# A change to a kernel

A Trainium2 kernel in Tile. Each change is traced through the code before it is run; then its result is given, and at the end why.

## The inputs

From the reference program:

~~~python
D_MODEL = 1024
BATCH = 1
SEQ = 1024
DEPTH = 1
N_HEADS = 8
HEAD_DIM = 64
V_DIM = 2 * HEAD_DIM
ATTN_QK = N_HEADS * 2 * HEAD_DIM
ATTN_V = N_HEADS * V_DIM
Q_BLOCK = 128
POOL_WINDOWS = (2, 4, 8, 16)
N_POOL_GROUPS = len(POOL_WINDOWS)
POOL_GROUP_IN = 128
POOL_IN = N_POOL_GROUPS * POOL_GROUP_IN
POOL_GROUP_OUT = D_MODEL // N_POOL_GROUPS
N_BRANCHES = 2
IN_COLS = 2 * ATTN_QK + ATTN_V + POOL_IN + N_BRANCHES * D_MODEL
D_FF = -(-8 * D_MODEL // (3 * 256)) * 256
ALPHA = (2 * DEPTH) ** 0.25
BETA = (8 * DEPTH) ** -0.25
LN_EPS = 1e-5
RMS_EPS = 1e-5
N_MOD = 6
kernel_name = "hybrid_diffattn_multipool_deepnorm_block"
_first_inputs = setup_inputs
_drawn_inputs = setup_inputs
def setup_inputs(seed: int = 0) -> dict:
    key = jax.random.key(seed)
    ks = jax.random.split(key, 20)
    n = jax.random.normal
    f32 = jnp.float32
    L, D = DEPTH, D_MODEL
    return {
        "x": n(ks[0], (BATCH, SEQ, D), f32),
        "c": n(ks[1], (BATCH, D), f32),
        "w_ada": n(ks[2], (L, D, N_MOD * D), f32) * (0.5 * D ** -0.5),
        "b_ada": n(ks[3], (L, N_MOD * D), f32) * 0.01,
        "w_in": n(ks[4], (L, D, IN_COLS), f32) * D ** -0.5,
        "lambda_q1": n(ks[5], (L, HEAD_DIM), f32) * 0.1,
        "lambda_k1": n(ks[6], (L, HEAD_DIM), f32) * 0.1,
        "lambda_q2": n(ks[7], (L, HEAD_DIM), f32) * 0.1,
        "lambda_k2": n(ks[8], (L, HEAD_DIM), f32) * 0.1,
        "sub_g": 1.0 + 0.02 * n(ks[9], (L, V_DIM), f32),
        "w_pool": n(ks[10], (L, N_POOL_GROUPS, POOL_GROUP_IN, POOL_GROUP_OUT), f32) * POOL_GROUP_IN ** -0.5,
        "pool_scale": 1.0 + 0.1 * n(ks[11], (L, D), f32),
        "w_out": n(ks[12], (L, D, D), f32) * (BETA * D ** -0.5),
        "ln1_g": 1.0 + 0.02 * n(ks[13], (L, D), f32),
        "ln1_b": 0.02 * n(ks[14], (L, D), f32),
        "w_ffn_in": n(ks[15], (L, D, 2 * D_FF), f32) * D ** -0.5,
        "w_ffn_out": n(ks[16], (L, D_FF, D), f32) * (BETA * D_FF ** -0.5),
        "ln2_g": 1.0 + 0.02 * n(ks[17], (L, D), f32),
        "ln2_b": 0.02 * n(ks[18], (L, D), f32),
    }
def setup_inputs(seed=0):
    import zlib
    import numpy as np
    out = dict(_first_inputs(seed))
    spreads = {}
    factors = {'b_ada': 8.0,
     'lambda_q1': 200.0,
     'lambda_k1': 8.0,
     'lambda_q2': 8.0,
     'lambda_k2': 8.0,
     'sub_g': 46.866,
     'pool_scale': 24.286,
     'ln1_g': 21.752,
     'ln1_b': 21.79,
     'ln2_g': 24.916,
     'ln2_b': 24.381,
     'w_ffn_in': 4.001,
     'w_ffn_out': 3.888}
    for name, (base, spread) in spreads.items():
        noise = np.random.default_rng([zlib.crc32(name.encode()), seed]).standard_normal(out[name].shape)
        drawn = base * np.exp(spread * noise) if base else spread * noise
        out[name] = __import__('jax').numpy.asarray(drawn.astype(out[name].dtype))
    for name, factor in factors.items():
        out[name] = (out[name] * factor).astype(out[name].dtype)
    return out
def setup_inputs(seed=0):
    import zlib
    import numpy as np
    out = dict(_drawn_inputs(seed))
    spreads = {}
    factors = {'sub_g': 2.883, 'ln1_b': 2.696, 'ln2_g': 2.98, 'ln2_b': 2.963}
    for name, (base, spread) in spreads.items():
        noise = np.random.default_rng([zlib.crc32(name.encode()), seed]).standard_normal(out[name].shape)
        drawn = base * np.exp(spread * noise) if base else spread * noise
        out[name] = __import__('jax').numpy.asarray(drawn.astype(out[name].dtype))
    for name, factor in factors.items():
        out[name] = (out[name] * factor).astype(out[name].dtype)
    return out
~~~

## The kernel

This version passes the check below. Parts that the changes do not touch are left out, as marked.

~~~python
import math
from contextlib import ExitStack
import concourse.bass as bass
import concourse.tile as tile
from concourse import mybir
from concourse.masks import make_identity
from concourse._compat import with_exitstack
F32 = mybir.dt.float32
F32R = mybir.dt.float32r
F16 = mybir.dt.float16
I32 = mybir.dt.int32
AF = mybir.ActivationFunctionType
ALU = mybir.AluOpType
PSUM = bass.MemoryType.PSUM
DRAM = bass.MemoryType.DRAM
P = 128
S = 1024
D = 1024
KT = D // P
NH = 8
DH = 64
DFF = 2816
NF = DFF // P
HF = 512
ALPHA = 2.0 ** 0.25
EPS = 1e-5
LAMBDA_INIT = 0.8 - 0.6 * math.exp(0.0)
OSH = 2.0 ** -44
LAM_MAX = 1e26
# ... lines 30 to 36 left out
):
# ... lines 38 to 45 left out
    const = ctx.enter_context(tc.tile_pool(name="const", bufs=1))
    small = ctx.enter_context(tc.tile_pool(name="small", bufs=3))
    big = ctx.enter_context(tc.tile_pool(name="big", bufs=1, reuse_waits="tile"))
    wp = ctx.enter_context(tc.tile_pool(name="wp", bufs=2, reuse_waits="tile"))
    pp = ctx.enter_context(tc.tile_pool(name="pp", bufs=1, space=PSUM))
    dram = ctx.enter_context(tc.tile_pool(name="dram", bufs=1, space=DRAM))
    def ps_s(nm):
        return pp.tile([P, 1024], F32, tag="s", bufs=2, name=nm)
    def ps_g(nm):
        return pp.tile([P, HF], F32, tag="x", bufs=4, name=nm)
    def ps_tr(nm):
        return pp.tile([P, 4, P], F32, tag="x", bufs=4, name=nm)
    ps_av = ps_g
    mixD = dram.tile([2, D, S], F32, tag="mixD", name="mixD")
    poolD = dram.tile([D, S], F32, tag="poolD", name="poolD")
    x1D = dram.tile([S, D], F32, tag="x1D", name="x1D")
    woD = dram.tile([D, D], F32, tag="woD", name="woD")
    midD = dram.tile([2, NF, P, HF], F32, tag="midD", name="midD")
    ident = const.tile([P, P], F32, name="ident")
    make_identity(nc, ident)
    ones = const.tile([P, P], F32, name="ones")
    nc.vector.memset(ones, 1.0)
    table = const.tile([P, 1920], F16, name="table")
    cols = const.tile([P, 57], F32, name="cols")
    cact = const.tile([P, KT], F32, name="cact")
    modc = const.tile([P, 48], F32, name="modc")
    psc = const.tile([P, KT], F32, name="psc")
    subc = const.tile([P, 1], F32, name="subc")
    nlam = const.tile([P, 1], F32, name="nlam")
    mhalf = const.tile([P, 4], F32, name="mhalf")
    nc.gpsimd.memset(mhalf, -0.5)
    def rsqrt(y, v, n, nm):
        nc.gpsimd.tensor_tensor(y, v, mhalf[:, 0:n], op=ALU.pow)
    def split(hi, lo, src, eng=None):
        nc.scalar.copy(hi, src)
        (eng or nc.vector).tensor_tensor(lo, src, hi.bitcast(F32), op=ALU.subtract)
    def mm3(ps, lh, ll, rh, rl, start, stop, skip=False):
        nc.tensor.matmul(ps, lh, rh, start=start, stop=False, skip_group_check=skip)
        nc.tensor.matmul(ps, lh, rl, start=False, stop=False, skip_group_check=skip)
        nc.tensor.matmul(ps, ll, rh, start=False, stop=stop, skip_group_check=skip)
    def load_raw(src, nm):
        raw = wp.tile([P, KT, P], F32, tag="raw", bufs=3, name=nm)
        nc.sync.dma_start(raw, src)
        return raw
    def wprep(src, nm, pool=None, pre="w", bufs=2, eng=None):
        raw = load_raw(src, nm + "_r")
        pool = pool or wp
        hi = pool.tile([P, KT, P], F32R, tag=pre + "hi", bufs=bufs, name=nm + "_h")
        lo = pool.tile([P, KT, P], F32R, tag=pre + "lo", bufs=bufs, name=nm + "_l")
        split(hi, lo, raw, eng)
        return hi, lo
    def wcols(w, c0):
        return w[:, c0:c0 + P].rearrange("(k p) c -> p k c", p=P)
    hT_h = big.tile([P, KT, S], F32R, tag="A", name="hT_h")
    hT_l = big.tile([P, KT, S], F32R, tag="B", name="hT_l")
    def proj(w, hf, nm):
        ps = ps_g(nm)
        hi, lo = w
        for k in range(KT):
            mm3(ps, hi[:, k, :], lo[:, k, :],
                hT_h[:, k, hf * HF:(hf + 1) * HF], hT_l[:, k, hf * HF:(hf + 1) * HF],
                k == 0, k == KT - 1)
        return ps
    def ln_stats(src, mv, nm):
        st = small.tile([P, 2, 6], F32, tag="bst", name=nm)
        for i in range(2):
            nc.vector.bn_stats(st[:, i, :], src[:, i * HF:(i + 1) * HF])
        nc.vector.bn_aggr(mv, st)
    def rstd_of(mv, n, nm):
        v = small.tile([P, n], F32, tag="rv%d" % n, name=nm + "_v")
        y = small.tile([P, n], F32, tag="ry%d" % n, bufs=4, name=nm + "_y")
        nc.gpsimd.tensor_scalar(v, mv, EPS, None, op0=ALU.add)
        rsqrt(y, v, n, nm)
        return y
    def norm(dst, src, nm):
        m = small.tile([P, 2], F32, tag="nmv", name=nm + "mv")
        ln_stats(src, m, nm + "st")
        r = rstd_of(m[:, 1:2], 1, nm + "rs")
        nc.vector.tensor_scalar(dst, src, m[:, 0:1], r, op0=ALU.subtract, op1=ALU.mult)
    def norm_affine(z, g, b, nm):
        m = small.tile([P, 2], F32, tag="nmv", name=nm + "mv")
        ln_stats(z, m, nm + "st")
        r = rstd_of(m[:, 1:2], 1, nm + "rs")
        nc.vector.scalar_tensor_tensor(z, z, m[:, 0:1], g, op0=ALU.subtract, op1=ALU.mult)
        nc.vector.scalar_tensor_tensor(z, z, r, b, op0=ALU.mult, op1=ALU.add)
    def finish(t, z, g, b):
        norm_affine(z, g, b, "n1_%d" % t)
        nc.sync.dma_start(x1D[t * P:(t + 1) * P, :], z)
    acc_tiles = {}
    def ada_step(j, k, pool):
        raw = wp.tile([P, D], F32, tag="raw", bufs=3, name="ada_%d_%d" % (j, k))
        nc.sync.dma_start(raw, wada[k * P:(k + 1) * P, j * D:(j + 1) * D])
        if k == 0:
            acc_tiles[j] = pool.tile([P, D], F32, tag="acc", bufs=1, name="acc%d" % j)
            nc.vector.tensor_scalar(acc_tiles[j], raw, cact[:, 0:1], None, op0=ALU.mult)
        else:
            nc.vector.scalar_tensor_tensor(acc_tiles[j], raw, cact[:, k:k + 1], acc_tiles[j],
                                           op0=ALU.mult, op1=ALU.add)
    def ada_fin(j):
        ps = ps_av("adaps%d" % j)
        for k in range(KT):
            nc.tensor.matmul(ps[:, k:k + 1], acc_tiles[j][:, k * P:(k + 1) * P], ones[:, 0:1],
                             start=True, stop=True)
        nc.vector.tensor_tensor(modc[:, j * KT:(j + 1) * KT], ps[:, 0:KT],
                                cols[:, j * KT:(j + 1) * KT], op=ALU.add)
        if j == 4:
            nc.vector.tensor_scalar(modc[:, j * KT:(j + 1) * KT], modc[:, j * KT:(j + 1) * KT],
                                    1.0, None, op0=ALU.add)
    def bcast_cols(ps, colv, n):
        for i in range(n):
            nc.tensor.matmul(ps[:, i * P:(i + 1) * P], colv[:, i:i + 1].to_broadcast((P, P)), ident,
                             start=True, stop=True, is_transpose=True)
    def bcast_row2(dst, j, banks):
        for i in range(2):
            bcast_cols(banks[i], modc[:, j * KT + 4 * i:j * KT + 4 * i + 4], 4)
            nc.scalar.copy(dst[:, i * HF:(i + 1) * HF], banks[i])
    def bcast_row(dst, j):
        for i in range(2):
            ps = ps_g("bps%d_%d" % (j, i))
            bcast_cols(ps, modc[:, j * KT + 4 * i:j * KT + 4 * i + 4], 4)
            nc.scalar.copy(dst[:, i * HF:(i + 1) * HF], ps)
    batch = [("u", 3, 3072 + 3 * P), ("u", 2, 3072 + 2 * P), ("q", 0, 0)]
    wb = {}
    with tc.tile_pool(name="pre", bufs=1, reuse_waits="tile") as pre:
        stage = pre.tile([P, P], F32, name="stage")
        stc = pre.tile([KT, P], F32, name="stc")
# ... lines 172 to 176 left out
        def ada_load(g):
            for nm, c0 in (("sc", D), ("sh", 0)):
                raw = pre.tile([P, KT, 256], F32, tag="x", bufs=6, name="r%s%d" % (nm, g))
                nc.sync.dma_start(raw, wada[:, c0 + g * 256:c0 + (g + 1) * 256].rearrange("(k p) c -> p k c", p=P))
                ada[nm, g] = raw
        xt = []
        for i in range(4):
            t = pre.tile([P, 2, D], F32, tag="x", bufs=6, name="x%d" % i)
# ... lines 185 to 190 left out
        ctanh = pre.tile([P, KT], F32, name="ctanh")
# ... lines 192 to 194 left out
        nT = pre.tile([P, KT, S], F32, name="nT")
        mv = [pre.tile([P, 2, 2], F32, tag="mv", bufs=4, name="mv%d" % b) for b in range(4)]
        rs = {}
        def x_stats(b):
            for i in range(2):
                ln_stats(xt[2 * b + i], mv[b][:, i, :], "xs%d" % (2 * b + i))
            rs[b] = rstd_of(mv[b][:, :, 1], 2, "rsx%d" % b)
        def x_norm(b):
            for i in range(2):
                ti = 2 * b + i
                nc.vector.tensor_scalar(xt[ti], xt[ti], mv[b][:, i, 0:1], rs[b][:, i:i + 1],
                                        op0=ALU.subtract, op1=ALU.mult)
                ps = ps_s("xtr%d" % ti).rearrange("p (a b) -> p a b", b=P)
                for k in range(KT):
                    nc.tensor.matmul(ps[:, k, :], xt[ti][:, k * P:(k + 1) * P], ident,
                                     start=True, stop=True, is_transpose=True)
                nc.scalar.copy(nT[:, :, ti * P:(ti + 1) * P], ps)
        accs, rows, psms = {}, {}, {}
        def ada_gemv(g, nms=("sc", "sh")):
            for nm in nms:
                accs[nm, g] = pre.tile([P, 256], F32, tag="a" + nm, bufs=2, name="a%s%d" % (nm, g))
            for kk in range(KT):
                for nm in nms:
                    raw, a = ada[nm, g], accs[nm, g]
                    if kk == 0:
                        nc.vector.tensor_scalar(a, raw[:, 0, :], cact[:, 0:1], None, op0=ALU.mult)
                    else:
                        nc.vector.scalar_tensor_tensor(a, raw[:, kk, :], cact[:, kk:kk + 1], a,
                                                       op0=ALU.mult, op1=ALU.add)
        def ada_gemv_pe(g, nm):
            ps = ps_g("gps%d" % g)
            for k in range(KT):
                nc.tensor.matmul(ps[0:1, 0:256], cact[:, k:k + 1], ada[nm, g][:, k, :],
                                 start=k == 0, stop=k == KT - 1)
            rows[nm, g] = pre.tile([1, 256], F32, tag="row", bufs=2, name="row%d" % g)
            nc.scalar.copy(rows[nm, g], ps[0:1, 0:256])
        def ada_cols(g, nms=("sc", "sh")):
            if g not in psms:
                psms[g] = ps_g("psm%d" % g)
            for nm in nms:
                for q in range(2):
                    o = psms[g][:, 2 * (nm == "sh") + q:2 * (nm == "sh") + q + 1]
                    qs = slice(q * P, (q + 1) * P)
                    if (nm, g) in rows:
                        nc.tensor.matmul(o, rows[nm, g][:, qs], ident[0:1, 0:1],
                                         start=True, stop=True, is_transpose=True)
                    else:
                        nc.tensor.matmul(o, accs[nm, g][:, qs], ones[:, 0:1], start=True, stop=True)
        def ada_h(g):
            psm = psms[g]
            ks = slice(2 * g, 2 * g + 2)
            kt_ = slice(KT + 2 * g, KT + 2 * g + 2)
            nc.vector.scalar_tensor_tensor(modc[:, kt_], psm[:, 0:2], 1.0, cols[:, kt_], op0=ALU.add, op1=ALU.add)
            nc.vector.tensor_tensor(modc[:, ks], psm[:, 2:4], cols[:, ks], op=ALU.add)
        def h_tile(k, eng=None):
            hfp = pre.tile([P, S], F32, tag="hf", bufs=2, name="hf%d" % k)
            nc.scalar.activation(hfp, nT[:, k, :], AF.Identity, bias=modc[:, k:k + 1],
                                 scale=modc[:, KT + k:KT + k + 1])
            split(hT_h[:, k, :], hT_l[:, k, :], hfp, eng)
        pb = {("u", 3): ps_s("pbu3"), ("u", 2): ps_s("pbu2")}
        pq = []
        def batch_mm(g0, n0=0, n1=6, step=1):
            if not pq:
                pq.extend((ps_g("pbq0"), ps_g("pbq1")))
            for k, (nm, g, _) in [(k, b) for k in (2 * g0, 2 * g0 + 1) for b in batch][n0:n1:step]:
                for hf in range(2):
                    cs = slice(hf * HF, (hf + 1) * HF)
                    ps = pq[hf] if nm == "q" else pb[nm, g][:, cs]
                    mm3(ps, wb[nm, g][0][:, k, :], wb[nm, g][1][:, k, :],
                        hT_h[:, k, cs], hT_l[:, k, cs], k == 0, k == KT - 1)
        def new_w(tag, nm, pool=wp, bufs=2):
            return pool.tile([P, KT, P], F32R, tag=tag, bufs=bufs, name=nm)
        def batch_w(n, raw):
            nm, gg, _ = batch[n]
            wb[nm, gg] = tuple(new_w(tg, "wb%d%s" % (n, tg), *((wp, 2) if n < 2 else (pre, 1))) for tg in ("whi", "wlo"))
            nc.scalar.copy(wb[nm, gg][0], raw)
        def batch_lo(n, raw):
            hi, lo = wb[batch[n][0:2]]
            nc.gpsimd.tensor_tensor(lo, raw, hi.bitcast(F32), op=ALU.subtract)
        def distances(i):
            it = pre.tile([P, 960], I32, tag="hf", bufs=2, name="it%d" % i)
            tf = pre.tile([P, 960], F32, tag="hf", bufs=2, name="tf%d" % i)
            nc.gpsimd.iota(it, pattern=[[-1, 960]], base=896 - 960 * i, channel_multiplier=1)
            nc.gpsimd.tensor_copy(tf, it)
            return tf
        def distances_end(i, tf):
            nc.vector.scalar_tensor_tensor(table[:, i * 960:(i + 1) * 960], tf, -1.0, tf,
                                           op0=ALU.mult, op1=ALU.min)
# ... lines 283 to 346 left out
        lamv = pre.tile([P, 4, DH], F32, name="lamv")
# ... lines 348 to 352 left out
        lp = pre.tile([P, 2, DH], F32, name="lp")
        l4 = lamv.rearrange("p (a b) d -> p a b d", b=2)
        nc.vector.tensor_tensor(lp, l4[:, :, 0, :], l4[:, :, 1, :], op=ALU.mult)
        le = pre.tile([P, 2], F32, name="le")
# ... lines 357 to 361 left out
    vec, pol = nc.vector.tensor_tensor, nc.gpsimd.tensor_tensor
    zs, s1_, s2_, n2_, pt_, hf_ = {}, {}, {}, {}, {}, {}
    def stats_of(src, nm):
        st = small.tile([P, 2, 6], F32, tag="bst", name=nm + "st")
        for i in range(2):
            nc.vector.bn_stats(st[:, i, :], src[:, i * HF:(i + 1) * HF])
        return stats_end(st, nm)
    def stats_end(st, nm):
        m = small.tile([P, 2], F32, tag="smv", bufs=8, name=nm + "mv")
        r = small.tile([P, 1], F32, tag="srs", bufs=8, name=nm + "rs")
        nc.vector.bn_aggr(m, st)
        nc.gpsimd.tensor_scalar(r, m[:, 1:2], EPS, None, op0=ALU.add)
        rsqrt(r, r, 1, nm)
        return m, r
    def affine(z, st, g, b):
        m, r = st
        nc.vector.scalar_tensor_tensor(z, z, m[:, 0:1], g, op0=ALU.subtract, op1=ALU.mult)
        nc.vector.scalar_tensor_tensor(z, z, r, b, op0=ALU.mult, op1=ALU.add)
    tcol = lambda t: slice((t % 4) * P, (t % 4 + 1) * P)
    def turn(t, n2):
        pt = []
        if t == 7:
            p8 = ps_s("m2_7t")
            pt = [p8[:, k * P:(k + 1) * P] for k in range(KT)]
        else:
            for q in range(2):
                p4 = ps_tr("m2_%dt%d" % (t, q))
                pt += [p4[:, i, :] for i in range(4)]
        for k in range(KT):
            nc.tensor.matmul(pt[k], n2[:, k * P:(k + 1) * P], ident, start=True, stop=True, is_transpose=True)
        return pt
    def modulate(dst, pt):
        for k in range(KT):
            nc.scalar.activation(dst[:, k, :], pt[k], AF.Identity,
                                 bias=modc[:, 24 + k:25 + k], scale=modc[:, 32 + k:33 + k])
    def S2(t):
        s2_[t] = stats_of(zs[t], "m2_%d" % t)
    def N(t):
        n2_[t] = zs[t] if t < 4 else cp.tile([P, D], F32, tag="n2", bufs=2, name="m2_%dn" % t)
        m, r = s2_[t]
        nc.vector.tensor_scalar(n2_[t], zs[t], m[:, 0:1], r, op0=ALU.subtract, op1=ALU.mult)
    def T(t):
        pt_[t] = turn(t, n2_[t])
    def M(t):
        hf_[t] = hr[:, :, tcol(t)] if t > 3 else zs[t].rearrange("p (a b) -> p a b", b=P)
        modulate(hf_[t], pt_[t])
    with ExitStack() as ctx2:
        at1 = ctx2.enter_context(tc.tile_pool(name="at1", bufs=1, reuse_waits="tile"))
        kd, qd, vt, gate = {}, {}, {}, {}
        def evac_q(h, hf, ps):
            sc = 2.0 ** (h - 2)
            for m in range(2):
                r = slice(m * DH, (m + 1) * DH)
                o = slice((1 - m) * DH, (2 - m) * DH)
                t = at1.tile([P, 2, HF], F32R, tag="qd%d" % m, bufs=3, name="q%d_%d_%d" % (h, hf, m))
                nc.scalar.mul(t[r, 0, :], ps[r, :], sc)
                nc.vector.scalar_tensor_tensor(t[r, 1, :], ps[r, :], sc, t[r, 0, :].bitcast(F32),
                                               op0=ALU.mult, op1=ALU.subtract)
                nc.sync.dma_start(t[o].bitcast(F32), t[r].bitcast(F32))
                qd[h, hf, m] = t
        def evac_k(h, hf, ps):
            cs = slice(hf * HF, (hf + 1) * HF)
            for m in range(2):
                if hf == 0:
                    kd[h, m] = at1.tile([P, S], F32R, tag="kd%d" % m, bufs=2, name="k%d_%d" % (h, m))
                t = kd[h, m]
                r = slice(m * DH, (m + 1) * DH)
                o = slice((1 - m) * DH, (2 - m) * DH)
                nc.scalar.copy(t[r, cs], ps[r, :])
                nc.vector.tensor_tensor(t[o, cs], ps[r, :], t[r, cs].bitcast(F32), op=ALU.subtract)
        def evac_v(h, hf, ps):
            if hf == 0:
                vt[h] = (at1.tile([P, KT, P], F32R, tag="vh", name="vh%d" % h),
                         at1.tile([P, KT, P], F32R, tag="vl", name="vl%d" % h))
            vT = at1.tile([P, HF], F32, tag="vT", name="vT%d_%d" % (h, hf))
            nc.scalar.copy(vT, ps)
            pt = ps_g("vtr%d_%d" % (h, hf))
            for i in range(4):
                nc.tensor.matmul(pt[:, i * P:(i + 1) * P], vT[:, i * P:(i + 1) * P], ident,
                                 start=True, stop=True, is_transpose=True)
            ks = slice(4 * hf, 4 * hf + 4)
            split(vt[h][0][:, ks, :], vt[h][1][:, ks, :], pt.rearrange("p (a b) -> p a b", b=P))
        pool_on_right = tc.tile_pool(name="pl", bufs=1, side="right", reuse_waits="tile")
        with pool_on_right as pl:
            u, pc = {}, {}
            def u_evac(g, srcs):
                u[g] = pl.tile([P, S + 16], F32, tag="u", bufs=3, name="u%d" % g)
                nc.vector.memset(u[g][:, 0:8], 0.0)
                nc.vector.memset(u[g][:, S + 8:S + 16], 0.0)
                for hf in range(2):
                    nc.scalar.copy(u[g][:, 8 + hf * HF:8 + (hf + 1) * HF], srcs[hf])
            def window(g):
                hw = 1 << g
                ug = u[g]
                cur = pl.tile([P, S + 16], F32, tag="wa", name="wa%d" % g)
# ... lines 457 to 459 left out
                for lev in range(g):
                    nxt = pl.tile([P, S + 16], F32, tag="wb" if lev % 2 == 0 else "wa", name="w%d_%d" % (g, lev))
# ... lines 462 to 467 left out
                ed = small.tile([P, 16], F32, tag="ed", bufs=2, name="ed%d" % g)
# ... lines 469 to 476 left out
                ph = pl.tile([P, S], F32R, tag="ph", name="ph%d" % g)
                pll = pl.tile([P, S], F32R, tag="pl", name="pl%d" % g)
# ... lines 479 to 481 left out
            def wpool(g):
                wr = pl.tile([P, 256], F32, tag="wr", name="wr%d" % g)
                nc.sync.dma_start(wr, w_pool[0, g])
                wh = pl.tile([P, 256], F32R, tag="wh", name="wph%d" % g)
                wl = pl.tile([P, 256], F32R, tag="wl", name="wpl%d" % g)
                split(wh, wl, wr)
                wpl[g] = (wh, wl)
            def pool_mm(g):
                wh, wl = wpl[g]
                ph, pll = pc[g]
                for m in range(2):
                    mi = 2 * g + m
                    for hf in range(2):
# ... lines 495 to 498 left out
                        po_ = pl.tile([P, HF], F32, tag="po", bufs=3, name="po%d_%d" % (mi, hf))
# ... lines 500 to 526 left out
        at = ctx2.enter_context(tc.tile_pool(name="at2", bufs=1, reuse_waits="tile"))
        def evac_gate(which, h, hf, ps):
            if hf == 0:
                gate[which, h] = at.tile([P, S], F32, tag="gate%s" % which, name="g%s%d" % (which, h))
            nc.scalar.activation(gate[which, h][:, hf * HF:(hf + 1) * HF], ps, AF.Tanh, scale=0.5)
        def scores(h, j, zt):
# ... lines 533 to 535 left out
            for m in range(2):
# ... lines 537 to 544 left out
                t = at.tile([P, S], F32, tag="s%d" % m, bufs=2, name="e%d_%d_%d" % (h, j, m))
                nm = small.tile([P, 1], F32, tag="nm", bufs=6, name="nm%d_%d_%d" % (h, j, m))
# ... lines 547 to 551 left out
            c1 = small.tile([P, 1], F32, tag="c1", bufs=4, name="c1_%d_%d" % (h, j))
# ... lines 553 to 556 left out
        def transposes(h, j, a, aT):
            js = slice((j % 2) * P, (j % 2 + 1) * P)
            for q in range(2):
                pt = ps_tr("at%d_%d_%d" % (h, j, q))
                for i in range(4):
                    kt = 4 * q + i
                    nc.tensor.matmul(pt[:, i, :], a[:, kt * P:(kt + 1) * P], ident,
                                     start=True, stop=True, is_transpose=True)
                split(aT[0][:, 4 * q:4 * q + 4, js], aT[1][:, 4 * q:4 * q + 4, js], pt)
        def av(h, g, aT, o_sb, sq):
            ps = ps_av("av%d_%d" % (h, g))
            vh, vl = vt[h]
            for k in range(KT):
                mm3(ps[:, 0:256], vh[:, k, :], vl[:, k, :], aT[0][:, k, :], aT[1][:, k, :],
                    k == 0, k == KT - 1)
            gs = slice((g % 2) * 256, (g % 2 + 1) * 256)
            nc.scalar.copy(o_sb[:, gs], ps[:, 0:256])
            nc.scalar.activation(sq[:, gs], ps[:, 0:256], AF.Square, scale=OSH)
        def rms(h, hf, sq, zt):
# ... lines 576 to 580 left out
            ms = small.tile([P, 4], F32, tag="ms", name=nm + "s")
            nc.scalar.copy(ms, ps[:, 0:4])
            zz = small.tile([P, 4], F32, tag="zz", name=nm + "z")
            v = small.tile([P, 4], F32, tag="zv", name=nm + "v")
            mk = small.tile([P, 4], F32, tag="zm", name=nm + "m")
            f = small.tile([P, 4], F32, tag="zf", name=nm + "f")
# ... lines 587 to 598 left out
        def mix(h, hf, o_sb, f):
            cs = slice(hf * HF, (hf + 1) * HF)
            nm = "mx%d_%d" % (h, hf)
            pt = at.tile([P, HF], F32, tag="pt", bufs=1, name=nm + "p")
# ... lines 603 to 609 left out
            if h == NH - 1 and hf == 1:
                mh = at.tile([P, KT, 256], F32R, tag="aTh", name=nm + "h")
                mh = mh.rearrange("p a b -> p (a b)")[:, 0:S].rearrange("p (a b) -> p a b", a=2)
            else:
                mh = at.tile([P, 2, HF], F32R, tag="mh", name=nm + "h")
# ... lines 615 to 622 left out
        def prep(key, c0):
            if key[1] < NH and key not in wts:
                wts[key] = wprep(wcols(win, c0), "w%s%d" % key)
        def run(key, hf, ev):
            if key[1] < NH:
                ev(key[1], hf, proj(wts[key], hf, "p%s%d_%d" % (key + (hf,))))
# ... lines 629 to 631 left out
        def wo_scale(k):
            if k == 0:
                ypart["g1r"] = at.tile([P, D], F32, tag="acc", name="g1r")
                bcast_row(ypart["g1r"], 2)
            ks = slice(k * P, (k + 1) * P)
            raw = wp.tile([P, D], F32, tag="raw", bufs=3, name="wos%d" % k)
            nc.sync.dma_start(raw, wo[ks, :])
            nc.gpsimd.tensor_tensor(raw, raw, ypart["g1r"], op=ALU.mult)
            nc.sync.dma_start(woD[ks, :], raw)
        def wo_prep(k):
            if k == 0:
                ypart["w"] = (big.tile([P, KT, D], F32R, tag="A", name="wo_h"),
                              big.tile([P, KT, D], F32R, tag="B", name="wo_l"))
            raw = wp.tile([P, D], F32, tag="raw", bufs=3, name="wor%d" % k)
            nc.sync.dma_start(raw, woD[k * P:(k + 1) * P, :])
            split(ypart["w"][0][:, k, :], ypart["w"][1][:, k, :], raw, nc.gpsimd)
        def out_load(t, mt):
            ts_ = slice(t * P, (t + 1) * P)
            nk = KT - 1 if t < 6 else KT
            for a in range(2):
                nc.sync.dma_start(mt[a][:, 0:nk, :].bitcast(F32),
                                  mixD[a, 0:nk * P, ts_].rearrange("(k p) s -> p k s", p=P))
        def out_mm(t, mt, ps=None, hfs=(0, 1)):
            ps = ps_s("y%d" % t) if ps is None else ps
            mt = [[m[:, k, :] for k in range(KT)] for m in mt]
            if t < 6:
                for a in range(2):
                    mt[a][KT - 1] = ypart["mh" if t < 4 else "mh1"][:, a, t % 4 * P:(t % 4 + 1) * P]
            for hf in hfs:
                cs = slice(hf * HF, (hf + 1) * HF)
                for k in range(KT):
                    mm3(ps[:, cs], mt[0][k], mt[1][k],
                        ypart["w"][0][:, k, cs], ypart["w"][1][:, k, cs], k == 0, k == KT - 1)
            return ps
        def out_res(t, ps, z, xr=None):
            if xr is None:
                xr = wp.tile([P, D], F32, tag="raw", bufs=3, name="xr%d" % t)
            nc.sync.dma_start(xr, x2[t * P:(t + 1) * P, :])
            nc.vector.scalar_tensor_tensor(z, xr, ALPHA, ps, op0=ALU.mult, op1=ALU.add)
        def ln_rows():
            t = at.tile([P, 2, D], F32, tag="aTl", name="ln1r")
            nc.sync.dma_start(t[:, 0, :], ln1_g[0:1, :].to_broadcast((P, D)))
            nc.sync.dma_start(t[:, 1, :], ln1_b[0:1, :].to_broadcast((P, D)))
            ypart["ln1"] = (t[:, 0, :], t[:, 1, :])
        mts = {}
        def early_load(t):
            if t == 0 or t == 4:
                mt = [at1.tile([P, KT, P], F32R, tag="kd%d" % a, bufs=2, name="mt%d_%d" % (t, a)) for a in range(2)]
            elif t == 1 or t == 5:
                mt = [at1.tile([P, KT, P], F32R, tag="qd%d" % a, bufs=3, name="mt%d_%d" % (t, a)) for a in range(2)]
            else:
                mt = [at.tile([P, KT, P], F32R, tag="s%d" % a, bufs=2, name="mt%d_%d" % (t, a)) for a in range(2)]
            mts[t] = mt
            out_load(t, mt)
        def early(t):
            ps = out_mm(t, mts[t])
            zs[t] = wp.tile([P, D], F32, tag="whi" if t % 2 == 0 else "wlo", bufs=2, name="z%d" % t)
            out_res(t, ps, zs[t])
        state = {}
        pend_av = []
        def rms_mix(h, hf, part):
            if h < 0:
                return
            o_sb, sq, zt = state[h, hf]
            if part == 0:
                state[h, hf, "f"] = rms(h, hf, sq, zt)
            else:
                mix(h, hf, o_sb, state[h, hf, "f"])
        for h in range(NH):
            if h == 0:
                zt = small.tile([P, 2, 8], F32, tag="zt", bufs=2, name="zt0")
# ... lines 703 to 747 left out
            for j in range(8):
                hf = j // 4
                if j % 4 == 0:
                    o_sb = at.tile([P, HF], F32, tag="o", bufs=2, name="o%d_%d" % (h, hf))
                    sq = at.tile([P, HF], F32, tag="sq", bufs=2, name="sq%d_%d" % (h, hf))
# ... lines 753 to 758 left out
                if j == 7 and not last:
                    zt = small.tile([P, 2, 8], F32, tag="zt", bufs=2, name="zt%d" % n)
                    nxt_a = scores(n, 0, zt)
                if ada_jobs:
                    jj, kk = ada_jobs.pop(0)
                    ada_step(jj, kk, at)
                    if kk == KT - 1:
# ... lines 766 to 768 left out
                if pend_av:
                    av(*pend_av.pop())
                if j % 2 == 0:
                    aT = (at.tile([P, KT, 256], F32R, tag="aTh", name="ah%d_%d" % (h, j)),
                          at.tile([P, KT, 256], F32R, tag="aTl", name="al%d_%d" % (h, j)))
# ... lines 774 to 776 left out
                if last and j == 7:
                    av(*pend_av.pop())
                    for fn in tail_fill:
                        fn()
    hp = ctx.enter_context(ExitStack())
    ffp = hp.enter_context(tc.tile_pool(name="ffp", bufs=1, reuse_waits="tile"))
    h0h = ffp.tile([P, KT, HF], F32R, name="h0h")
    h0l = ffp.tile([P, KT, HF], F32R, name="h0l")
    zxs = ExitStack()
    zxp = zxs.enter_context(tc.tile_pool(name="zx", bufs=1, reuse_waits="tile"))
    zx = zxp.tile([P, 4, D], F32, name="zx")
    evp = hp.enter_context(tc.tile_pool(name="ev", bufs=1, side="right", reuse_waits="tile"))
    hrs = ExitStack()
    hrp = hrs.enter_context(tc.tile_pool(name="hr", bufs=1, side="right", reuse_waits="tile"))
    hr = hrp.tile([P, KT, HF], F32, name="hr")
    b11 = (h0h[:, 0:4, :], h0l[:, 0:4, :])
    b21 = (h0h[:, 4:8, :], h0l[:, 4:8, :])
    BR = 4
    chain = {}
    def prod(ps, w, x, start, stop):
        for k in range(4):
            mm3(ps, w[0][:, k, :], w[1][:, k, :], x[0][:, k, :], x[1][:, k, :],
                start and k == 0, stop and k == 3, True)
    def first_w(f, rawg, eng=None):
        w = (wp.tile([P, KT, P], F32R, tag="whi", bufs=2, name="wg%d_h" % f),
             wp.tile([P, KT, P], F32R, tag="wlo", bufs=2, name="wg%d_l" % f))
        split(*w, rawg, eng)
        return w
    def first_mm(f, w):
        a = ps_g("fa%d" % f)
        bc = ps_s("fb%d" % f)
        prod(a, [o[:, 0:4, :] for o in w], b11, True, False)
        prod(bc[:, 0:HF], [o[:, 4:8, :] for o in w], b21, True, True)
        chain[f] = (a, None, bc)
    def first_cp(f):
        a, _, bc = chain[f]
        p1 = evp.tile([P, HF], F32, tag="c11", bufs=4, name="p1_%d" % f)
        nc.scalar.copy(p1, a)
        chain[f] = (a, p1, bc)
    def first_add(f, keep):
        a, p1, bc = chain[f]
        nc.vector.tensor_tensor(p1, p1, bc[:, 0:HF], op=ALU.add)
        if not keep:
            chain[f] = (a, p1, None)
    gload = lambda f: load_raw(wcols(wfi, f * P), "rg%d" % f)
    uload = lambda f: load_raw(wcols(wfi, DFF + f * P), "ru%d" % f)
    cps = ExitStack()
    cp = cps.enter_context(tc.tile_pool(name="cp", bufs=1, reuse_waits="tile"))
    l1g = cp.tile([P, D], F32, name="l1g")
    l1b = cp.tile([P, D], F32, name="l1b")
# ... lines 827 to 829 left out
    for t in (6, 7):
        mt[t] = [cp.tile([P, KT, P], F32R, tag="mt%d" % a, bufs=2, name="mt%d_%d" % (t, a)) for a in range(2)]
        out_load(t, mt[t])
    xr = wp.tile([P, D], F32, tag="raw", bufs=3, name="xr4")
    for t in range(4, 8):
        zs[t] = zx[:, t - 4, :]
    y_, w_ = {4: ypart["y4"], 5: ypart["y5"]}, {}
    ops_ = {}
    def rest_w(f, rawg, rawu, step):
        r11, r12, r21, r22 = rawg[:, 0:4, :], rawg[:, 4:8, :], rawu[:, 0:4, :], rawu[:, 4:8, :]
        if step == 0:
            ops_[f] = []
            ops_[f, "s"] = [evp.tile([P, 4, P], F32, tag="st", bufs=2, name="ws%d_%d" % (f, i)) for i in range(2)]
        def op_split(src):
            n = len(ops_[f])
            o = (fp.tile([P, 4, P], F32R, tag="oh", bufs=4, name="oh%d_%d" % (f, n)),
                 fp.tile([P, 4, P], F32R, tag="ol", bufs=4, name="ol%d_%d" % (f, n)))
            split(*o, src)
            ops_[f].append(o)
        sa, sb = ops_[f, "s"]
        if step == 0:
            pol(sa, r21, r22, op=ALU.add)
        elif step == 1:
            vec(sb, sa, r11, op=ALU.subtract)
            op_split(sb)
        elif step == 2:
            op_split(sa)
            pol(sa, r11, r21, op=ALU.subtract)
            vec(sb, r12, sb, op=ALU.subtract)
        elif step == 3:
            op_split(sa)
        elif step == 4:
            op_split(sb)
        else:
            op_split(r22)
    def X3(t, step):
        o11, o21 = [[o.bitcast(F32) for o in cut(b, t)] for b in (b11, b21)]
        x = hr[:, 4:8, tcol(t)]
        e = pol if t < 7 else vec
        if step == 0:
            f4_[t] = ev_tile("h4s%d" % t).rearrange("p (a b) -> p a b", b=P)
            vec(f4_[t], o21[0], tt2[t], op=ALU.subtract)
        elif step == 1:
            e(x, tt2[t], o11[0], op=ALU.subtract)
            e(x, x, o11[1], op=ALU.subtract)
        elif step == 2:
            split(*cut(t3, t), x)
        elif step == 3:
            pol(f4_[t], f4_[t], o21[1], op=ALU.add)
        else:
            split(*cut(t4, t), f4_[t])
    f4_ = {}
    def R(t):
        out_res(t, y_[t], zs[t], xr)
    def S1(t):
        s1_[t] = stats_of(zs[t], "n1_%d" % t)
    def A(t):
        affine(zs[t], s1_[t], l1g, l1b)
        nc.sync.dma_start(x1D[t * P:(t + 1) * P, :], zs[t])
    def H(t, eng=None):
        split(h0h[:, :, tcol(t)], h0l[:, :, tcol(t)], hf_[t], eng)
    def X(t):
        js = tcol(t)
        x12, x22 = hr[:, 0:4, js], hr[:, 4:8, js]
        vec(x12, x12, b11[0][:, :, js].bitcast(F32), op=ALU.subtract)
        vec(x12, x12, b11[1][:, :, js].bitcast(F32), op=ALU.subtract)
    def big_ops():
        oA = big.tile([P, 4, 4, HF], F32R, tag="A", name="oA")
        oB = big.tile([P, 4, 4, HF], F32R, tag="B", name="oB")
        return (oA[:, 0], oA[:, 1]), (oA[:, 2], oA[:, 3]), (oB[:, 0], oB[:, 1]), (oB[:, 2], oB[:, 3])
    cut = lambda o, t: (o[0][:, :, tcol(t)], o[1][:, :, tcol(t)])
    tt2 = {}
    def B22h(t):
        nc.scalar.copy(cut(b22, t)[0], hr[:, 4:8, tcol(t)])
    def B22l(t):
        o = cut(b22, t)
        pol(o[1], hr[:, 4:8, tcol(t)], o[0].bitcast(F32), op=ALU.subtract)
    def X2(t):
        x12, x22 = hr[:, 0:4, tcol(t)], hr[:, 4:8, tcol(t)]
        tt2[t] = x22 if t < 7 else th_tile("t2s").rearrange("p (a b) -> p a b", b=P)
        vec(tt2[t], x22, x12, op=ALU.subtract)
    def X2h(t):
        nc.scalar.copy(cut(t2, t)[0], tt2[t])
    def X2l(t):
        o = cut(t2, t)
        vec(o[1], tt2[t], o[0].bitcast(F32), op=ALU.subtract)
    with tc.manual_schedule(engines={nc.vector.engine, nc.gpsimd.engine, nc.tensor.engine, nc.scalar.engine}):
        R(4); S1(4); S2(3); A(4); N(3); S2(4); N(4)
        y_[6] = out_mm(6, mt[6], None, (0,))
        R(5); S1(5); A(5); S2(5)
        H(0, nc.gpsimd); N(5); H(1, nc.gpsimd)
        T(4); M(4)
        w_[0] = first_w(0, gload(0), nc.gpsimd)
        out_mm(6, mt[6], y_[6], (1,))
        T(3)
        R(6); S1(6); H(2); A(6); X(4); M(3); S2(6); H(3); N(6)
        y_[7] = out_mm(7, mt[7], None, (0,))
        T(5); M(5)
        w_[1] = first_w(1, gload(1), nc.gpsimd)
        X(5)
        out_mm(7, mt[7], y_[7], (1,))
        t2, t3, t4, b22 = big_ops()
        T(6)
        B22h(4); B22h(5); M(6); B22l(4)
        R(7); S1(7); X2(4); X2h(4); B22h(6); B22l(5); B22l(6)
        first_mm(0, w_[0])
        first_cp(0)
        A(7); S2(7); X2(5); X2l(4)
        w_[2] = first_w(2, gload(2), nc.gpsimd)
        first_mm(1, w_[1])
        first_cp(1)
        X2h(5)
        N(7); first_add(0, False); T(7)
        w_[3] = first_w(3, gload(3), nc.gpsimd)
        M(7)
        cps.close()
        zxs.close()
        o1 = hp.enter_context(tc.tile_pool(name="o1", bufs=1, reuse_waits="tile")).tile([P, KT, HF], F32R, name="o1")
        t1 = (o1[:, 0:4, :], o1[:, 4:8, :])
        fp = hp.enter_context(tc.tile_pool(name="fp", bufs=1, reuse_waits="tile"))
        ev_tile = lambda nm: fp.tile([P, HF], F32, tag="ev", bufs=4, name=nm)
        th_tile = lambda nm: fp.tile([P, HF], F32, tag="th", bufs=4, name=nm)
        X(6); X2(6); X2l(5); X2h(6); X3(4, 0); X3(5, 0); X3(6, 0); X2l(6); first_add(1, False)
        rg0, ru0 = gload(0), uload(0)
        rest_w(0, rg0, ru0, 0)
        B22h(7); B22l(7)
        X3(4, 1); X3(5, 1)
        X(7); X2(7); X2h(7)
        rest_w(0, rg0, ru0, 1)
        X2l(7)
        rest_w(0, rg0, ru0, 2)
        X3(6, 1)
        first_mm(2, w_[2])
        first_cp(2)
        for t in range(4, 8):
            split(*cut(t1, t), hr[:, 0:4, tcol(t)])
        first_add(2, False)
        X3(7, 0); X3(7, 1)
        X3(4, 3); X3(5, 3); X3(6, 3); X3(7, 3)
        X3(4, 2); X3(5, 2); X3(6, 2); X3(7, 2)
        first_mm(3, w_[3])
        rest_w(0, rg0, ru0, 3)
        first_cp(3)
        first_add(3, False)
        rest_w(0, rg0, ru0, 4)
        X3(4, 4); X3(5, 4); X3(6, 4); X3(7, 4)
        rest_w(0, rg0, ru0, 5)
    if True:
        def rest_mm(f):
            a, c11, bc = chain.pop(f)
            c = (ps_s("fc%d" % f) if bc is None else bc)[:, HF:]
            ops = ops_.pop(f)
            prod(a, ops[0], t2, False, False)
            u2 = ev_tile("u2_%d" % f)
            nc.scalar.copy(u2, a)
            prod(c, ops[1], t1, True, False)
            p5 = ev_tile("p5_%d" % f)
            nc.scalar.copy(p5, c)
            prod(a, ops[2], t3, False, False)
            nc.vector.tensor_tensor(p5, p5, a, op=ALU.add)
            prod(c, ops[3], b22, False, True)
            nc.vector.tensor_tensor(u2, u2, c, op=ALU.add)
            prod(a, ops[4], t4, False, True)
            for half, (g, u) in enumerate(((c11, a), (u2, p5))):
                th = th_tile("th%d_%d" % (f, half))
                nc.scalar.activation(th, g, AF.Tanh, scale=0.5)
                nc.vector.scalar_tensor_tensor(th, th, 1.0, g, op0=ALU.add, op1=ALU.mult)
                nc.vector.scalar_tensor_tensor(th, th, 0.5, u, op0=ALU.mult, op1=ALU.mult)
                (nc.gpsimd if f == NF - 1 else nc.sync).dma_start(midD[half, f], th)
        for f in range(NF):
            if f > 0:
                rawg, rawu = gload(f), uload(f)
            if f >= BR:
                first_mm(f, first_w(f, rawg))
                first_cp(f)
                first_add(f, True)
            if f > 0:
                for step in range(6):
                    rest_w(f, rawg, rawu, step)
            rest_mm(f)
            if f == 0:
                hrs.close()
    hp.close()
    NK = NF // 2
    mA = big.tile([P, 16, HF], F32, tag="A", name="mA")
    mB = big.tile([P, 16, HF], F32, tag="B", name="mB")
    with tc.tile_pool(name="fo", bufs=1, reuse_waits="tile") as fo:
        m12 = fo.tile([P, NK, HF], F32, name="m12")
        m11, m21 = mA[:, 0:NK, :], mB[:, 0:NK, :]
        opt = lambda tag, nm: fo.tile([P, HF], F32R, tag=tag, bufs=4, name=nm)
        ops0 = (opt("moh", "moh2_0"), opt("mol", "mol2_0"))
        zlo = fo.tile([P, 4, D], F32, name="zlo")
        e3 = fo.tile([P, 4, HF], F32, name="e3")
        wx = fo.tile([P, NK, HF], F32, name="wx")
        m22 = fo.tile([P, NK, HF], F32, name="m22")
# ... lines 1025 to 1031 left out
        for t in range(2):
            s_ = ps_s("ob%d" % t)
            b += [s_[:, 0:HF], s_[:, HF:]]
        def wblock(i, j, p, n):
            return wfo[(i * NK + p) * P:(i * NK + p + n) * P, j * HF:(j + 1) * HF].rearrange("(f p) c -> p f c", p=P)
        def mload(dst, half, k0, cuts, q):
            for p, e in zip(cuts, cuts[1:]):
                q.dma_start(dst[:, p:e, :], midD[half, k0 + p:k0 + e].rearrange("f p c -> p f c"))
        raws, ops, src = {}, {(2, 0): (ops0, None)}, {}
        def wload(q, p, i, j):
            n = min(2, NK - p)
            r = wp.tile([P, 2, HF], F32, tag="raw", bufs=3, name="w%d_%d" % (q, p))
            nc.sync.dma_start(r[:, 0:n, :], wblock(i, j, p, n))
            raws[q, p] = r[:, 0:n, :]
        WSRC = {2: (1, 0), 1: (0, 0), 6: (1, 1), 3: (1, 1), 7: (0, 0)}
        def loads(q, k):
            if k % 2 == 0 and q in WSRC:
                wload(q, k, *WSRC[q])
        def sums(q, k):
# ... lines 1051 to 1064 left out
            elif q == 6:
                pol(m11_, m21_, m11_, op=ALU.subtract)
                vec(x, w, x, op=ALU.subtract)
                r = m11_, x
            elif q == 3:
# ... lines 1070 to 1080 left out
        def splits(q, k):
            nm = "%d_%d" % (q, k)
            m = ops0 if (q, k) == (2, 0) else (opt("moh", "moh" + nm), opt("mol", "mol" + nm))
            w = wp.tile([P, 2, HF], F32R, tag=("whi", "wlo")[cnt[0] % 2], bufs=2, name="wo" + nm)
            cnt[0] += 1
            split(m[0], m[1], src[q, k][0])
            split(w[:, 0, :], w[:, 1, :], src[q, k][1])
            ops[q, k] = (m, w)
        def x1load(t, cs, xr):
            nc.sync.dma_start(xr, x1D[t * P:(t + 1) * P, cs])
            return xr
        def residual(z, c, cs, xr):
            vec(z, c, g2r[:, cs], op=ALU.mult)
            nc.vector.scalar_tensor_tensor(z, xr, ALPHA, z, op0=ALU.mult, op1=ALU.add)
        def shift(st):
            m, r = st
            nm = small.tile([P, 1], F32, tag="snm", bufs=4, name="nmr")
            pol(nm, m[:, 0:1], r, op=ALU.mult)
            nc.gpsimd.tensor_scalar(nm, nm, -1.0, None, op0=ALU.mult)
            return m, r, nm
        def norm_act(z, st):
            nc.scalar.activation(z, z, AF.Identity, bias=st[2], scale=st[1])
        def gain_pool(z, cs):
            pol(z, z, l2g[:, cs], op=ALU.mult)
            pol(z, z, l2b[:, cs], op=ALU.add)
        def zl(t):
            residual(zlo[:, t, lo_], zlo[:, t, lo_], lo_, x1load(t, lo_, xr[:, t % 2 * HF:t % 2 * HF + HF]))
        def zr(t):
            residual(zlo[:, t, hi_], zlo[:, t, hi_], hi_, x1load(t, hi_, xr[:, t % 2 * HF:t % 2 * HF + HF]))
            st_[t] = shift(stats_of(zlo[:, t, :], "n2_%d" % t))
        def zn(t):
            norm_act(zlo[:, t, :], st_[t])
        def zo(t):
            gain_pool(zlo[:, t, :], slice(0, D))
            nc.sync.dma_start(out2[t * P:(t + 1) * P, :], zlo[:, t, :])
        bst = {}
        def c22(t):
            z = zhi[:, t, hi_]
            residual(z, z, hi_, m11[:, 4 + t, :])
            bst[t] = e3[:, t, 0:12].rearrange("p (a b) -> p a b", b=6)
            nc.vector.bn_stats(bst[t][:, 1, :], z)
        def last_stats(t):
            z = zhi[:, t, lo_]
            residual(z, a[t], lo_, m11[:, t, :])
            nc.vector.bn_stats(bst[t][:, 0, :], z)
        def last_norm(t):
            st_[4 + t] = stats_end(bst[t], "n2_%d" % (4 + t))
            if t < 3:
                st_[4 + t] = shift(st_[4 + t])
        def last_half(t, cs, ap):
            z = zhi[:, t, cs]
            if ap:
                norm_act(z, st_[4 + t])
                gain_pool(z, cs)
            else:
                affine(z, st_[4 + t][0:2], l2g[:, cs], l2b[:, cs])
            (nc.scalar if cs is hi_ else nc.sync).dma_start(out2[(4 + t) * P:(5 + t) * P, cs], z)
        st_ = {}
        def chunk(dst, half, k0, p, e, q):
            q.dma_start(dst[:, p:e, :], midD[half, k0 + p:k0 + e].rearrange("f p c -> p f c"))
        def t4_load():
            for p, e in ((0, 4), (4, NK)):
                nc.sync.dma_start(m21[:, p:e, :], wblock(1, 0, p, e - p))
        def t4_sum(k):
            pol(m21[:, k, :], m21[:, k, :], wx[:, k, :], op=ALU.subtract)
        xh = [xr[:, 0:HF], xr[:, HF:]]
        hooks = {}
        def hook(q, k, fn, *args):
            hooks.setdefault((q, k), []).append((fn, args))
        hook(2, 4, bcast_row2, g2r, 5, a[2:4])
        for k, (p, e) in ((1, (0, 4)), (5, (4, NK))):
            hook(1, k, chunk, m21, 1, 0, p, e, nc.gpsimd)
            hook(1, k, chunk, m22, 1, NK, p, e, nc.gpsimd)
        hook(1, 6, nc.sync.dma_start, l2g, ln2_g[0:1, :].to_broadcast((P, D)))
        hook(1, 6, nc.sync.dma_start, l2b, ln2_b[0:1, :].to_broadcast((P, D)))
# ... lines 1156 to 1169 left out
        def evac(q, t):
            lo, hi = zlo[:, t, lo_], zlo[:, t, hi_]
            if q == 2:
                nc.scalar.copy(lo, b[t])
            elif q == 1:
                vec(lo, lo, a[t], op=ALU.add)
# ... lines 1176 to 1201 left out
        def go(q, k, t):
            m, w = ops[q, k]
            ts_ = slice(t * P, (t + 1) * P)
            acc = b if q in (2, 5, 3) else a
            mm3(acc[t], m[0][:, ts_], m[1][:, ts_], w[:, 0, :], w[:, 1, :],
                q in first_ and k == 0, q in final and k == NK - 1, True)
# ... lines 1208 to 1240 left out
_INS = ['x', 'c', 'w_ada', 'b_ada', 'w_in', 'lambda_q1', 'lambda_k1', 'lambda_q2', 'lambda_k2', 'sub_g',
        'w_pool', 'pool_scale', 'w_out', 'ln1_g', 'ln1_b', 'w_ffn_in', 'w_ffn_out', 'ln2_g', 'ln2_b']
_OUTS = [((1, 1024, 1024), 'float32')]
def kernel(**inputs):
# ... lines 1245 to 1251 left out
    for name in _INS:
        a = _np.ascontiguousarray(inputs[name])
        arrays[f"in_{name}_dram"] = a
        args.append(nc.dram_tensor(f"in_{name}_dram", a.shape, _mybir.dt.from_np(a.dtype), kind="ExternalInput").ap())
    for i, (shape, dtype) in enumerate(_OUTS):
        dt = _mybir.dt.from_np(_np.dtype(dtype))
        args.append(nc.dram_tensor(f"out_{i}_dram", shape, dt, kind="ExternalOutput").ap())
# ... lines 1259 to 1264 left out
~~~

## The check

Each version is built for the chip and then run in the instruction-level simulator with its race detector on. The run must end, and the outputs must be finite and agree with the reference within bounds. A version can fail by a data race, a semaphore race, a deadlock, NaN or inf, wrong values, a read of memory that it has not written, or a refusal by the build. The simulator fills memory that was never written with NaN and refuses most reads of bytes that still belong to an earlier tile. Tile gives a tile its slot at its first write; tiles of one tag take their slots in the order in which the code first writes them, while other ready work may be reordered; a deadlock over slots is found when the kernel is built.

## Change 1, to the kernel above

~~~diff
--- before.py
+++ after.py
@@ -867,7 +867,7 @@
         x = hr[:, 4:8, tcol(t)]
         e = pol if t < 7 else vec
         if step == 0:
-            f4_[t] = ev_tile("h4s%d" % t).rearrange("p (a b) -> p a b", b=P)
+            f4_[t] = (ev_tile if t < 6 else th_tile)("h4s%d" % t).rearrange("p (a b) -> p a b", b=P)
             vec(f4_[t], o21[0], tt2[t], op=ALU.subtract)
         elif step == 1:
             e(x, tt2[t], o11[0], op=ALU.subtract)
@@ -913,6 +913,30 @@
     def X2l(t):
         o = cut(t2, t)
         vec(o[1], tt2[t], o[0].bitcast(F32), op=ALU.subtract)
+    def rest_a(f):
+        a, c11, bc = chain[f]
+        c = (ps_s("fc%d" % f) if bc is None else bc)[:, HF:]
+        prod(a, ops_[f][0], t2, False, False)
+        u2 = ev_tile("u2_%d" % f)
+        nc.scalar.copy(u2, a)
+        prod(c, ops_[f][1], t1, True, False)
+        p5 = ev_tile("p5_%d" % f)
+        nc.scalar.copy(p5, c)
+        chain[f] = a, c, c11, u2, p5
+    def rest_b(f):
+        a, c, c11, u2, p5 = chain.pop(f)
+        ops = ops_.pop(f)
+        prod(a, ops[2], t3, False, False)
+        vec(p5, p5, a, op=ALU.add)
+        prod(c, ops[3], b22, False, True)
+        vec(u2, u2, c, op=ALU.add)
+        prod(a, ops[4], t4, False, True)
+        for half, (g, u) in enumerate(((c11, a), (u2, p5))):
+            th = th_tile("th%d_%d" % (f, half))
+            nc.scalar.activation(th, g, AF.Tanh, scale=0.5)
+            nc.vector.scalar_tensor_tensor(th, th, 1.0, g, op0=ALU.add, op1=ALU.mult)
+            nc.vector.scalar_tensor_tensor(th, th, 0.5, u, op0=ALU.mult, op1=ALU.mult)
+            (nc.gpsimd if f == NF - 1 else nc.sync).dma_start(midD[half, f], th)
     with tc.manual_schedule(engines={nc.vector.engine, nc.gpsimd.engine, nc.tensor.engine, nc.scalar.engine}):
         R(4); S1(4); S2(3); A(4); N(3); S2(4); N(4)
         y_[6] = out_mm(6, mt[6], None, (0,))
@@ -970,45 +994,25 @@
         first_mm(3, w_[3])
         rest_w(0, rg0, ru0, 3)
         first_cp(3)
+        rest_a(0)
         first_add(3, False)
         rest_w(0, rg0, ru0, 4)
         X3(4, 4); X3(5, 4); X3(6, 4); X3(7, 4)
         rest_w(0, rg0, ru0, 5)
-    if True:
-        def rest_mm(f):
-            a, c11, bc = chain.pop(f)
-            c = (ps_s("fc%d" % f) if bc is None else bc)[:, HF:]
-            ops = ops_.pop(f)
-            prod(a, ops[0], t2, False, False)
-            u2 = ev_tile("u2_%d" % f)
-            nc.scalar.copy(u2, a)
-            prod(c, ops[1], t1, True, False)
-            p5 = ev_tile("p5_%d" % f)
-            nc.scalar.copy(p5, c)
-            prod(a, ops[2], t3, False, False)
-            nc.vector.tensor_tensor(p5, p5, a, op=ALU.add)
-            prod(c, ops[3], b22, False, True)
-            nc.vector.tensor_tensor(u2, u2, c, op=ALU.add)
-            prod(a, ops[4], t4, False, True)
-            for half, (g, u) in enumerate(((c11, a), (u2, p5))):
-                th = th_tile("th%d_%d" % (f, half))
-                nc.scalar.activation(th, g, AF.Tanh, scale=0.5)
-                nc.vector.scalar_tensor_tensor(th, th, 1.0, g, op0=ALU.add, op1=ALU.mult)
-                nc.vector.scalar_tensor_tensor(th, th, 0.5, u, op0=ALU.mult, op1=ALU.mult)
-                (nc.gpsimd if f == NF - 1 else nc.sync).dma_start(midD[half, f], th)
-        for f in range(NF):
-            if f > 0:
-                rawg, rawu = gload(f), uload(f)
-            if f >= BR:
-                first_mm(f, first_w(f, rawg))
-                first_cp(f)
-                first_add(f, True)
-            if f > 0:
-                for step in range(6):
-                    rest_w(f, rawg, rawu, step)
-            rest_mm(f)
-            if f == 0:
-                hrs.close()
+    for f in range(NF):
+        if f > 0:
+            rawg, rawu = gload(f), uload(f)
+        if f >= BR:
+            first_mm(f, first_w(f, rawg))
+            first_cp(f)
+            first_add(f, True)
+        if f > 0:
+            for step in range(6):
+                rest_w(f, rawg, rawu, step)
+            rest_a(f)
+        rest_b(f)
+        if f == 0:
+            hrs.close()
     hp.close()
     NK = NF // 2
     mA = big.tile([P, 16, HF], F32, tag="A", name="mA")
~~~

### Trace

1. Hunks in order.
   - X3 step 0: `h4s4`, `h4s5` stay in pool `fp` tag "ev" (bufs=4). `h4s6`, `h4s7` move to tag "th" (bufs=4).
   - New `rest_a(f)`: products 0 and 1, the PSUM tile `fc` (tag "s"), and `u2`, `p5` (tag "ev"). It rewrites `chain[f]` as a 5-tuple.
   - New `rest_b(f)`: products 2, 3 and 4, two "th" tiles, and the stores to `midD`. It pops `chain` and `ops_`.
   - `rest_a(0)` enters the manual schedule between `first_cp(3)` and `first_add(3, False)`.
   - The old `rest_mm` goes. The loop calls `rest_a(f)` for f > 0 and `rest_b(f)` for every f.

2. Names. Are `ev_tile` and `th_tile` bound when X3 runs? They are assigned after `zxs.close()`, and the first `X3(4, 0)` follows on the `X(6); X2(6)` line. `t2`, `t3`, `t4`, `b22` come from `big_ops()` and `t1` from `o1`, both before `rest_a(0)`. `vec` is `nc.vector.tensor_tensor`, so those two calls are the old instructions. Every name is bound.

3. Slots of tag "ev". First writes in code order: `h4s4` at X3(4,0), `h4s5` at X3(5,0), then `u2_0` and `p5_0` in `rest_a(0)`. That is four tiles on four slots. This matters because X3(4,4) to X3(7,4), the last readers of the h4s tiles, come after `rest_a(0)`. With all four h4s tiles in "ev", `u2_0` would have waited on instructions behind it in the fixed engine order. With two moved, `u2_0` and `p5_0` take unused slots and no wait points forward. For f=1, `u2_1` and `p5_1` need slots of `h4s4` and `h4s5`, whose last reads X3(4,4) and X3(5,4) are earlier in the code. This tag closes.

4. Slots of tag "th". First writes in order: `h4s6` at X3(6,0), `t2s` at X2(7), `h4s7` at X3(7,0). That is three of four. X3(6,0) stands on the line before `B22h(7)`, so it precedes X2(7), and none of the three waits. `th0_0` takes the fourth slot in `rest_b(0)`. `th0_1` needs a release: `t2s` is last read by X3(7,1), and `h4s6` by X3(6,4). Both are inside the manual block, before `rest_b(0)`. Shape and dtype are `[P, HF]` F32 in both tags, so the rearrange to `[P,4,128]` still holds and pool bytes do not change.

5. PSUM tag "s", two slots of 4 KiB, two banks each. First writes from `first_mm(0)` onward: `fb0`, `fb1`, `m2_7t`, `fb2`, `fb3`, and now `fc0` before `first_add(3, False)`. One assignment by hand:
   - `fb0` takes slot 0 and `fb1` slot 1.
   - `m2_7t` takes slot 0 after `first_add(0, False)`.
   - `fb2` takes slot 1 after `first_add(1, False)`.
   - `fb3` takes slot 0 after `M(7)`.
   - `fc0` takes slot 1 after `first_add(2, False)`.

   Is the last release behind `rest_a(0)` on some fixed queue? `first_add(2, False)` follows the `t1` split loop and precedes `first_mm(3, w_[3])`, so it is earlier on VectorE. `fb3` may stay live through `rest_a(0)`, because slot 1 suffices. No forward wait arises.

6. PSUM tag "x", four slots of one bank. `fa0` to `fa3` hold all four from `first_mm(3)` on. `rest_a(0)` requests no "x" tile; it only writes `a` of `chain[0]`. For f=4, `fa4` waits for `fa0`, released after the last reader of `a` in `rest_b(0)`, three iterations earlier. Closed.

7. Operands of `rest_a(0)`. `ops_[0][0]` is appended at step 1 by `op_split(sb)` and `ops_[0][1]` at step 2 by `op_split(sa)`; both steps precede. `t2` columns t=4..7: X2h(4), X2h(5), X2h(6), X2h(7) and X2l(4), X2l(5), X2l(6), X2l(7) are all printed earlier, the last being `X2l(7)` just before `rest_w(0, rg0, ru0, 2)`. `t1` is written by `split(*cut(t1, t), hr[:, 0:4, tcol(t)])` for t=4..7, earlier too. `t3`, `t4` and `b22` are not touched by `rest_a`. Nothing is read before it is written.

8. Slots of tag "oh"/"ol", bufs=4, five operands for f=0. `oh0_0` to `oh0_3` come from steps 1 to 4. `oh0_4` at step 5 needs a fifth, hence the release of `oh0_0`. Its only reader is `prod(a, ops_[f][0], t2, False, False)`, now in `rest_a(0)` ahead of step 5. Later in the loop, f=1: `rest_a(1)` follows all six steps, so the ScalarE copy of `oh1_4` waits on a matmul written after it. Can that close a cycle? That matmul needs only `oh1_0`, `ol1_0`, `t2` and the accumulator `a`, none of which comes from `oh1_4`, and this region is outside the manual schedule. No cycle follows.

9. Accumulation state. In `first_mm(0)`, `prod(a, ..., True, False)` starts the bank of `fa0`. `rest_a` adds with start False, and `rest_b` adds products 2 and 4 with start False. By the Trainium skill's page on PSUM, a `first_mm` matmul clears the bits of its whole 2 KiB bank over the written quadrants. So does any start land in `fa0`'s bank in between? None: `c` is `[:, HF:]`, the second bank of `fc0`, and the other starts go to their own tiles. In `c`, product 1 starts and product 3 continues. `fb3` is in the other slot. For f=4, `bc[:, 0:HF]` and `c` are separate banks of one tile. Sums stay intact.

10. Values between the halves. `u2` copies `a` after product 0, before product 2 changes it; `p5` copies `c` after product 1, before product 3. The write-after-read edges ScalarE to TensorE are on tracked tiles, so the scheduler orders them, and per the skill's PSUM page the hardware allows a synchronised read inside a group. The two copies and their matmuls otherwise touch different banks. In `rest_b` the sums `p5 += a` after product 2 and `u2 += c` after product 3 keep the old sequence. Each VectorE operation there has at most one PSUM input, `a` or `c`, except the gating step. That step takes `th` from SBUF with `u=a` from PSUM for half 0, and `p5` from SBUF for half 1.

11. The dictionary handover. `rest_a(0)` puts a 5-tuple under key 0. `first_add(3, False)` unpacks key 3 only, a 3-tuple. For f=1..3 `rest_a(f)` reads a 3-tuple with `bc` None; for f=4..21 `bc` is kept by `first_add(f, True)`. `rest_b` then pops the 5-tuple. f=21 stores by the gpsimd queue as before. `rest_b(0)` runs without a second `rest_a(0)`, so product 0 is added once. `c11` for f=0 was finished by `first_add(0, False)`.

12. Fixed queues around the insertion. TensorE: `first_mm(3)`, then the products of `rest_a(0)`. ScalarE: the step 3 copy, `first_cp(3)`, the `u2` and `p5` copies, then the step 4 copy. VectorE: the step 3 low part, `first_add(3)`, then onward. Each wait inside `rest_a(0)` points to an instruction earlier in the code by steps 3, 5 and 7, so there is no loop across queues. `hrs.close()` still follows f=0; the last reads of `hr`, in the `t1` splits and X3 steps 1 and 2, precede it.

13. Weighing. No fault was met. The riskiest new access is the first write of `u2_0` in the manual block, which would deadlock with a full "ev" tag; the line `(ev_tile if t < 6 else th_tile)` closes it. Next is `fc0`, closed by `first_add(2, False)` standing before `first_mm(3, w_[3])`. The forecast is a pass.

Verdict before the run: it passes the check (chance of passing: 92 in 100).

### Result

The version passed the check.

## Why change 1 passed

A near version deadlocked:

~~~text
DeadlockException: Deadlock detected!
Tile rg2_8858 (needed by I-8859, InstDMACopy from kernel.py::88) is waiting for a slot of tag 'raw' of pool 'wp' (bufs=3); all of that tag's slots are held by rg1_8751, ru0_8540, ru1_8753.
Tile u2_0_8668 (needed by I-8669, InstTensorCopy from kernel.py::921) is waiting for a slot of tag 'ev' of pool 'fp' (bufs=4); all of that tag's slots are held by h4s4_8530, h4s5_8532, h4s6_8534, h4s7_8607.
Tile ws1_1_8756 (needed by I-8758, InstTensorTensor from kernel.py::853) is waiting for a slot of tag 'st' of pool 'ev' (bufs=2); all of that tag's slots are held by ws0_1_8543, ws1_0_8755.
[cut]
~~~

From that version to this one:

~~~diff
--- before.py
+++ after.py
@@ -868,5 +868,5 @@
         e = pol if t < 7 else vec
         if step == 0:
-            f4_[t] = ev_tile("h4s%d" % t).rearrange("p (a b) -> p a b", b=P)
+            f4_[t] = (ev_tile if t < 6 else th_tile)("h4s%d" % t).rearrange("p (a b) -> p a b", b=P)
             vec(f4_[t], o21[0], tt2[t], op=ALU.subtract)
         elif step == 1:
~~~

The tightest place is the call `rest_a(0)` inside the manual schedule. It first-writes `u2_0` and `p5_0` in tag "ev" (bufs=4), while the h4s tiles stay live until `X3(4, 4); X3(5, 4); X3(6, 4); X3(7, 4)`, printed after it. ScalarE order is fixed there. The copy `nc.scalar.copy(u2, a)` stands ahead of the ScalarE copies in `split(*cut(t4, t), f4_[t])`, which read the h4s tiles.

The near version kept all four h4s tiles in "ev". The message names that pair: `u2_0` waits for a slot held by `h4s4`, `h4s5`, `h4s6` and `h4s7`. Their readers queue behind the copy that waits. The waits of `rg2` and `ws1_1` are likely consequences: `ru0` and `ws0_1` are still needed by steps 5 and 4 of `rest_w(0, ...)`.

`(ev_tile if t < 6 else th_tile)` leaves two h4s tiles in "ev", so `u2_0` and `p5_0` make four. Tag "th" holds `h4s6`, `t2s`, `h4s7`: three of four. In the kernel before the change, `u2_0` was first written in `rest_mm(0)`, after all the X3 step 4 calls.

The rule comes from the code and the message: a slot must be released by work that a fixed queue does not place behind the waiting write.

On a chip. No chip run of this version is shown, and a pass in the simulator leaves that open.

The trace in hindsight. The forecast was right. Step 3 decided it: four "ev" tiles on four slots, with the forward wait the near run then showed; step 4 closed "th".

Step 4: "stands on the line before `B22h(7)`" is false; `rg0, ru0 = gload(0), uload(0)` and `rest_w(0, rg0, ru0, 0)` lie between.

Step 6: "three iterations earlier" is false; f=0 to f=4 is four.

Step 8: "Its only reader" is false; the VectorE subtraction in `split` also reads `oh0_0`, as `hi.bitcast(F32)`, at step 1 of `rest_w(0, ...)`, before the matmul.

Step 10: "except the gating step" is false; the gating operations also take at most one PSUM input, `a`.

None of these changes the finding. The pass settles the build's slot doubts of steps 5 and 8. No step rested on left-out lines.

To carry over. When work is moved into a manually scheduled block, count the tiles of each tag live at every new first write. Check that no release it needs comes from an instruction that a fixed queue places behind it.
